# A change to a kernel

A Trainium2 kernel in Tile for eight cores. Each change is traced through the code before it is run; then its result is given, and at the end why.

## The inputs

From the reference program:

~~~python
D_MODEL = 1024
BATCH = 1
SEQ = 512
DEPTH = 2
N_EVEN = (DEPTH + 1) // 2
N_ODD = DEPTH // 2
EPS = 1e-6
N_MOD = 6
ATTN_WIDTH = D_MODEL // 2
HEAD_DIM = 64
N_HEADS = ATTN_WIDTH // HEAD_DIM
Q_PER_KV = 4
N_KV_HEADS = N_HEADS // Q_PER_KV
KV_WIDTH = N_KV_HEADS * HEAD_DIM
WINDOW = 128
BLOCK = 128
CONV_WIDTH = D_MODEL - ATTN_WIDTH
CONV_K = 3
IN_WIDTH = ATTN_WIDTH + 2 * KV_WIDTH + 3 * CONV_WIDTH
SPLITS = (ATTN_WIDTH,
          ATTN_WIDTH + KV_WIDTH,
          ATTN_WIDTH + 2 * KV_WIDTH,
          ATTN_WIDTH + 2 * KV_WIDTH + CONV_WIDTH,
          ATTN_WIDTH + 2 * KV_WIDTH + 2 * CONV_WIDTH)
MIX_OUT_WIDTH = ATTN_WIDTH + CONV_WIDTH
POOL_SIZES = (2, 4, 8, 16)
N_POOL_GROUPS = len(POOL_SIZES)
POOL_GROUP = D_MODEL // N_POOL_GROUPS
N_EXPERTS = 16
N_EXPERT_GROUPS = 4
EXPERTS_PER_GROUP = N_EXPERTS // N_EXPERT_GROUPS
TOP_K = 2
EXPERT_FF = 256
kernel_name = "hybrid_swa_conv_pool_grouped_moe_adaln"
_drawn_inputs = setup_float32
def setup_float32(seed: int = 0) -> dict:
    key = jax.random.key(0)
    ks = jax.random.split(key, 20)
    f32 = jnp.float32
    nrm = lambda k, shape, sc: jax.random.normal(k, shape, f32) * sc
    return {
        "x": nrm(ks[0], (BATCH, SEQ, D_MODEL), 1.0),
        "c": nrm(ks[1], (BATCH, D_MODEL), 1.0),
        "w_ada": nrm(ks[2], (DEPTH, D_MODEL, N_MOD * D_MODEL), 0.5 * D_MODEL ** -0.5),
        "b_ada": nrm(ks[3], (DEPTH, N_MOD * D_MODEL), 0.02),
        "norm_mix": 1.0 + nrm(ks[4], (DEPTH, D_MODEL), 0.05),
        "norm_ffn": 1.0 + nrm(ks[5], (DEPTH, D_MODEL), 0.05),
        "w_in": nrm(ks[6], (N_EVEN, D_MODEL, IN_WIDTH), D_MODEL ** -0.5),
        "w_out": nrm(ks[7], (N_EVEN, MIX_OUT_WIDTH, D_MODEL), MIX_OUT_WIDTH ** -0.5),
        "sinks": nrm(ks[8], (N_EVEN, N_HEADS), 0.5),
        "conv_w": nrm(ks[9], (N_EVEN, CONV_K, CONV_WIDTH), CONV_K ** -0.5),
        "w_pool": nrm(ks[10], (N_ODD, N_POOL_GROUPS, POOL_GROUP, POOL_GROUP), POOL_GROUP ** -0.5),
        "pool_scale": 1.0 + nrm(ks[11], (N_ODD, D_MODEL), 0.1),
        "w_router": nrm(ks[12], (D_MODEL, N_EXPERTS), D_MODEL ** -0.5),
        "b_router": nrm(ks[13], (N_EXPERTS,), 0.01),
        "w_gate": nrm(ks[14], (DEPTH, N_EXPERTS, D_MODEL, EXPERT_FF), D_MODEL ** -0.5),
        "w_up": nrm(ks[15], (DEPTH, N_EXPERTS, D_MODEL, EXPERT_FF), D_MODEL ** -0.5),
        "w_down": nrm(ks[16], (DEPTH, N_EXPERTS, EXPERT_FF, D_MODEL), EXPERT_FF ** -0.5),
        "norm_final": 1.0 + nrm(ks[17], (D_MODEL,), 0.05),
    }
def setup_float32(seed=0):
    import zlib
    import numpy as np
    out = dict(_drawn_inputs(seed))
    spreads = {}
    factors = {'sinks': 3.131}
    for name, (base, spread) in spreads.items():
        noise = np.random.default_rng([zlib.crc32(name.encode()), seed]).standard_normal(out[name].shape)
        drawn = base * np.exp(spread * noise) if base else spread * noise
        out[name] = __import__('jax').numpy.asarray(drawn.astype(out[name].dtype))
    for name, factor in factors.items():
        out[name] = (out[name] * factor).astype(out[name].dtype)
    return out
def setup_inputs():
    return {k: jnp.asarray(v).astype(jnp.bfloat16) for k, v in setup_float32(0).items()}
~~~

## The kernel

This version passes the check below. Parts that the changes do not touch are left out, as marked.

~~~python
from contextlib import ExitStack
import ml_dtypes
import numpy as np
import concourse.bass as bass
from concourse import mybir
BF = mybir.dt.bfloat16
F32 = mybir.dt.float32
I32 = mybir.dt.int32
U32 = mybir.dt.uint32
ALU = mybir.AluOpType
ACTF = mybir.ActivationFunctionType
X = mybir.AxisListType.X
GROUPS = [list(range(8))]
ALL8 = ("core_a", "core_b", "hbm")
EPS = 1e-6
NEG = -1.0e30
CAP = 32
ROUNDS = (0, 32)
PARTS = (((0,), (2,)), ((1,), (3,)), ((4, 5), (6, 7)))
FORCE = 0
SHARED = {"pay0": "s_pay0", "pay1": "s_pay1", "pay2": "s_pay2", "wada0": "s_wada", "wada1": "s_wada", "x": "s_x", "ysend": "s_x", "uT": "s_ut", "htok": "s_ut", "ht2": "s_ut",
          "hid": "s_hid", "junk1": "s_hid", "cu": "s_cu", "xh": "s_cu", "win": "s_win", "sqf": "s_win", "wins": "s_wins", "hn": "s_wins", "junk0": "s_h4", "h4": "s_h4",
          "cgs": "s_cgs", "h2": "s_cgs", "xoT": "s_h3", "h3": "s_h3", "sq": "s_sq", "hb": "s_hb", "gb": "s_gb",
          "fb_00": "s_cgs", "fb_01": "s_h3", "fb_mix": "s_cgs", "fb_10": "s_h4", "fb_11": "s_h3"}
def _order(tc, a, b, sync):
    cls = mybir.DependencyClass.Sync if sync else mybir.DependencyClass.NoSync
    tc.add_manual_dep(a.ins, b.ins.name, mybir.DependencyInfo(cls, mybir.DependencyReason.DATA), reason="order")
class _InOrder:
    def __init__(self, tc, engine):
        self.tc, self.engine, self.last, self.active = tc, engine, None, True
    def __getattr__(self, name):
        call = getattr(self.engine, name)
        def run(*args, **kw):
            inst = call(*args, **kw)
            if self.last is not None and self.active:
                _order(self.tc, inst, self.last, False)
            self.last = inst
            return inst
        return run
def input_shard_spec():
    return {
        "c": (None, ALL8),
        "w_ada": (None, ALL8, None),
        "w_gate": (None, ALL8, None, None),
        "w_up": (None, ALL8, None, None),
        "w_down": (None, ALL8, None, None),
    }
def _tables():
# ... lines 49 to 55 left out
    t["iotap"] = np.tile(slot.reshape(-1), (128, 1))
# ... lines 57 to 59 left out
    t["iotap2"] = np.tile(p2.reshape(-1), (128, 1))
    t["iota4"] = np.tile(np.arange(4), (128, 1))
    t["iota64"] = np.tile(np.arange(4) * 64, (128, 1))
    mlt = np.zeros((4, 4, 4))
    for j in range(4):
        for i in range(4):
            mlt[:, j, i] = 1.0 if i < j else 0.0
    t["mlt"] = np.tile(mlt.reshape(-1), (128, 1))
    e = np.zeros((128, 2, 128))
# ... lines 69 to 72 left out
    for k, v in t.items():
        off[k] = (o, o + v.shape[1])
        o += v.shape[1]
        cols.append(v)
    return off, np.concatenate(cols, 1).astype(ml_dtypes.bfloat16)
def _attn_bias():
    i = np.arange(128)[:, None]
    j = np.arange(256)[None, :]
    dist = i + 128 - j
    ok = (dist >= 0) & (dist < 128)
    out = np.zeros((8, 128, 256), np.float32)
    for h in range(8):
        out[h] = np.where(ok, dist * 2.0 ** (-(h + 1.0)), -NEG)
    return out.reshape(8 * 128, 256)
# ... lines 87 to 102 left out
def kernel(tc, ins, outs):
    nc = tc.nc
    G, SP = nc.gpsimd, nc.sync
    T, V, S = _InOrder(tc, nc.tensor), _InOrder(tc, nc.vector), _InOrder(tc, nc.scalar)
    GO = _InOrder(tc, nc.gpsimd)
    out = outs[0]
    with tc.sbuf_pool(name="sb", bufs=1) as sb, tc.sbuf_pool(name="wk", bufs=2) as wk, \
            tc.psum_pool(name="pb", bufs=5) as pb, tc.psum_pool(name="pm", bufs=3) as pm:
        seen = {}
        def st(shape, dt, name):
            k = seen.get(name, 0)
            seen[name] = k + 1
            return sb.tile(shape, dt, name="%s_%d" % (name, k), tag=SHARED.get(name, "%s@%d" % (name, k)))
        def big(shape, dt=F32):
            return pb.tile(shape, dt, name="big", tag="big")
        def small(shape, dt=F32):
            return pm.tile(shape, dt, name="small", tag="small")
        def after(a, b, sync=True):
            _order(tc, a, b, sync)
        queue = []
        def load(depth=3, gate=None, **kw):
            d = SP.dma_start(**kw)
            if queue:
                after(d, queue[-1], sync=False)
            if depth and len(queue) >= depth:
                after(d, queue[-depth])
            if gate is not None:
                after(d, gate)
            if depth:
                queue.append(d)
            return d
        ada_in = [st([128, 8, n], F32, "adaall") for n in (16, 32, 48)]
        cat = st([128, 8, 64], BF, "cat")
        rcv = [[st([128, 8, len(p[0] + p[1]), CAP], BF, "rcv") for p in PARTS] for _ in range(2)]
        grcv = [st([16, 8, CAP + 2], BF, "grcv") for _ in range(2)]
        yrcv = [[st([128, n], BF, "yr") for n in (1024, 512, 512)] for _ in range(2)]
        xhalo = st([128, 1024], BF, "xhalo")
        oall = [st([128, 8, 256], BF, "oall%d" % q) for q in range(2)]
        landing = ada_in + [cat] + rcv[0] + rcv[1] + grcv + yrcv[0] + yrcv[1] + [xhalo] + oall
        exch = {}
        def open_exchange(landing):
            own = ExitStack()
            exch["cc"] = own.enter_context(tc.collective(replica_groups=GROUPS, shared_outs=[t[:] for t in landing],
                                                         sems=len(landing)))
            exch["sems"] = list(exch["cc"].sems)
            return own
        def send(dst, src, **pattern):
            sem = exch["sems"].pop(0)
            inc = exch["cc"].remote_dma_broadcast_einops(dst, src, remote_sem=sem, **pattern)
            exch["cc"].wait_inc(sem, inc, acquire=[dst])
        main_exchange = open_exchange(landing)
        off, ctab = _tables()
        ctab_d = nc.inline_tensor(ctab, name="ctab")
        cb = st([128, ctab.shape[1] - 128], BF, "cb")
        ident_t = st([128, 128], BF, "ident")
        c_sb = st([128, 1], BF, "c")
        S.dma_start(out=c_sb[:], in_=ins["c"][0, :].rearrange("(p o) -> p o", o=1))
        S.dma_start(out=ident_t[:], in_=ctab_d[:, 0:128])
        x_sb = st([128, 4, 1024], BF, "x")
        wada0 = st([128, 6144], BF, "wada0")
        def ldx(i):
            load(20, out=x_sb[:, i, :], in_=ins["x"][0, i * 128:(i + 1) * 128, :])
        def ldada0(i, **kw):
            load(out=wada0[:, i * 1024:(i + 1) * 1024], in_=ins["w_ada"][0, :, i * 1024:(i + 1) * 1024], **kw)
# ... lines 167 to 178 left out
        for l in range(2):
            g8 = st([64, 8], F32, "gs8")
            V.memset(g8[:], NEG)
            gs8s.append(g8)
            gp_ = st([16, 8, CAP + 2], BF, "gpay")
            V.memset(gp_[:], 0.0)
            gpays.append(gp_)
        ldx(0)
        ldx(1)
        ldada0(0, depth=20)
        ldada0(1, depth=20)
        pid = SP.partition_id()
        kvh = SP.snap(pid // 4)
        ldx(2)
        ldx(3)
# ... lines 194 to 202 left out
        def ldwin(m, lo, o, gate=None):
            load(20, gate=gate, out=win[:, :, m, lo:lo + 64], in_=w_in[:, bass.ds(o, 64)].rearrange("(k p) c -> p k c", p=128))
        ldwin(0, 0, pid * 64)
        ldwin(1, 0, kvh * 64 + 512)
        ldwin(0, 64, pid * 64 + 768)
        ldwin(1, 64, pid * 64 + 1280)
        abias = st([128, 256], F32, "abias")
        sink = st([128, 1], BF, "sink")
# ... lines 211 to 214 left out
        def first_loads():
            ldwin(2, 0, kvh * 64 + 640, gate=part0_red[0])
            ldwin(2, 64, pid * 64 + 1792)
            bias_d = nc.inline_tensor(_attn_bias(), name="abias")
            load(0, out=abias[:], in_=bias_d[bass.ds(pid * 128, 128), :])
            load(0, out=sink[:], in_=ins["sinks"][0:1, bass.ds(pid, 1)].partition_broadcast(128).rearrange("p a b -> p (a b)"))
            load(0, out=convw[64:128, :], in_=ins["conv_w"][0][:, bass.ds(pid * 64, 64)].rearrange("k c -> c k"),
                 allow_slow_non_contiguous=True)
            for i in range(2, 6):
                ldada0(i)
            for r in range(0, 8, 2):
                if r == 6:
                    load(0, out=xo[:], in_=ins["x"][0][bass.ds(pid * 64, 64), :])
                for k in range(2):
                    load(4, out=wout[k * 64:(k + 1) * 64, r:r + 2, :],
# ... lines 230 to 236 left out
        def ldup(l, gate=None):
            for k in range(0, 8, 4):
                for e in range(2):
                    load(out=wg[:, l, e, k:k + 4], gate=gate,
                         in_=ins["w_gate"][l, e, k * 128:(k + 4) * 128, :].rearrange("(k p) f -> p k f", p=128))
                    gate = None
                    load(out=wu[:, l, e, k:k + 4], in_=ins["w_up"][l, e, k * 128:(k + 4) * 128, :].rearrange("(k p) f -> p k f", p=128))
        def lddown(l, gate=None):
            for e in range(2):
                for f in range(2):
                    load(out=wd[:, l, e, f], gate=gate, in_=ins["w_down"][l, e, f * 128:(f + 1) * 128, :])
                    gate = None
        def cbs(k, p=128):
            return cb[0:p, off[k][0] - 128:off[k][1] - 128]
        ident = ident_t[:]
        dummy = st([128, 1], F32, "dummy")
        S.activation(out=dummy[:], in_=zer[:, 0:1], func=ACTF.Tanh)
        def warm(n, w=512):
            if not T.active:
                return
            ps = small([128, 512])
            for _ in range(n):
                T.matmul(ps[:, 0:w], lhsT=zer[:, 0:128], rhs=zer[:, 0:w], start=True, stop=True)
        def rsqrt(dst, mean, on_pool=False):
            p = dst.shape[0]
            t = wk.tile([p, 1], F32, name="rs_t")
            (GO if on_pool else V).tensor_scalar(out=t[:], in0=mean, scalar1=EPS, scalar2=None, op0=ALU.add)
            GO.tensor_tensor(out=dst, in0=t[:], in1=mhalf[0:p, :], op=ALU.pow)
        cth = st([128, 1], F32, "cth")
        S.activation(out=cth[:], in_=c_sb[:], func=ACTF.Tanh, scale=0.5)
        cnd = st([128, 1], F32, "cnd")
        V.tensor_scalar(out=cnd[:], in0=cth[:], scalar1=0.5, scalar2=0.5, op0=ALU.mult, op1=ALU.add)
        cnd2 = st([128, 1], F32, "cnd2")
        V.tensor_tensor(out=cnd2[:], in0=cnd[:], in1=c_sb[:], op=ALU.mult)
        chl = st([128, 2], BF, "chl")
        V.tensor_copy(chl[:, 0:1], cnd2[:])
        V.tensor_tensor(out=chl[:, 1:2], in0=cnd2[:], in1=chl[:, 0:1], op=ALU.subtract)
        warm(10)
        mod = st([128, 96], F32, "mod")
        badaT = st([128, 96], F32, "badaT")
        gam = st([128, 48], F32, "gam")
        part0_red = []
        def ada_part(k, l, w, c0, c1):
            n = c1 - c0
            ps = small([128, n, 2])
            for i in range(n):
                T.matmul(ps[:, i, :], lhsT=w[:, (c0 + i) * 128:(c0 + i + 1) * 128], rhs=chl[:], start=True, stop=True)
            part = st([128, n], F32, "adap")
            part0_red.append(V.tensor_reduce(out=part[:], in_=ps[:], axis=X, op=ALU.add))
            return part
        def ada_join(k, l, c0, c1):
            msl = mod[:, l * 48 + c0:l * 48 + c1]
            V.tensor_reduce(out=msl, in_=ada_in[k][:].rearrange("p r n -> p n r"), axis=X, op=ALU.add)
            V.tensor_tensor(out=msl, in0=msl, in1=badaT[:, l * 48 + c0:l * 48 + c1], op=ALU.add)
        def md(l, j):
            return mod[:, l * 48 + j * 8:l * 48 + j * 8 + 8]
        def scale_of(l, j, gcol, name):
            t = st([128, 8], F32, name)
            V.scalar_tensor_tensor(out=t[:], in0=md(l, j), scalar=1.0, in1=gam[:, gcol:gcol + 8], op0=ALU.add, op1=ALU.mult)
            return t
        ss0 = st([128, 4], F32, "ss0")
# ... lines 298 to 300 left out
        def moments(i):
            q = wk.tile([128, 2], F32, name="half_ss")
            if i < 3:
                if i % 2 == 0:
                    junk = st([128, 1024], BF, "junk0")
                    S.activation(out=junk[:], in_=x_sb[:, i, :], func=ACTF.Square, scale=1.0 / 32, accum_out=ss0[:, i:i + 1])
                else:
                    junk = st([128, 1024], BF, "junk1")
                    V.tensor_tensor_reduce(out=junk[:], in0=x_sb[:, i, :], in1=x_sb[:, i, :], scale=1.0 / 1024, scalar=0.0,
                                           op0=ALU.mult, op1=ALU.add, accum_out=ss0[:, i:i + 1])
            else:
                junk = st([128, 1024], BF, "junk0")
                S.activation(out=junk[:, 0:512], in_=x_sb[:, i, 0:512], func=ACTF.Square, scale=1.0 / 32, accum_out=q[:, 0:1])
# ... lines 314 to 316 left out
                GO.tensor_tensor(out=ss0[:, i:i + 1], in0=q[:, 0:1], in1=q[:, 1:2], op=ALU.add)
            rsqrt(rstd0[:, i:i + 1], ss0[:, i:i + 1], on_pool=True)
        def xtile(i):
            V.tensor_scalar(out=diag[:, i, :], in0=ident, scalar1=rstd0[:, i:i + 1], scalar2=None, op0=ALU.mult)
            pss = []
            for hf in range(2):
                ps = big([128, 4, 128])
                for k in range(4):
                    dt = hf * 4 + k
                    T.matmul(ps[:, k, :], lhsT=x_sb[:, i, dt * 128:(dt + 1) * 128], rhs=diag[:, i, :], start=True, stop=True)
                pss.append(ps)
            return pss
        def xput(i, pss):
            for hf in range(2):
                o = uT[:, hf * 4:hf * 4 + 4, i * 128:(i + 1) * 128]
                (V.tensor_copy(o, pss[hf][:]) if hf else S.copy(out=o, in_=pss[hf][:]))
        moments(0)
        moments(1)
# ... lines 335 to 338 left out
        part0 = ada_part(0, 0, wada0, 0, 16)
        send(ada_in[0][:], part0[:], repeat="R p f -> S p R f")
        first_loads()
        xput(1, p1)
# ... lines 343 to 345 left out
        T.transpose(tpb[:], rowsB[:], ident[0:48, 0:48])
        warm(3)
        p2 = xtile(2)
        warm(2)
        moments(3)
        S.copy(out=badaT[:], in_=tpa[:])
        S.copy(out=gam[:], in_=tpb[:])
        ada_join(0, 0, 0, 16)
        a1_0 = scale_of(0, 1, 0, "a1_0")
        b1b = st([128, 8], BF, "b1b")
        V.tensor_copy(b1b[:], md(0, 0))
        p3 = xtile(3)
        xput(2, p2)
        wins = st([128, 8, 3, 128], BF, "wins")
        def scale_win(lo, hi):
            for dt in range(8):
                if dt % 2 == 0:
                    V.tensor_scalar(out=wins[:, dt, lo:hi], in0=win[:, dt, lo:hi], scalar1=a1_0[:, dt:dt + 1], scalar2=None, op0=ALU.mult)
                else:
                    S.activation(out=wins[:, dt, lo:hi], in_=win[:, dt, lo:hi], func=ACTF.Copy, scale=a1_0[:, dt:dt + 1])
        scale_win(0, 2)
# ... lines 367 to 375 left out
        V.tensor_scalar(out=nqb[:], in0=pbp[:, 0:1], scalar1=-0.125, scalar2=None, op0=ALU.mult)
# ... lines 377 to 406 left out
        def project(hh, m):
# ... lines 408 to 414 left out
            elif m == 1:
                V.tensor_scalar(out=kT[:, c0:c1], in0=ps[0:64, :], scalar1=pbs[0:64, 1:2], scalar2=None, op0=ALU.add)
                S.activation(out=cgs[64:128, c0:c1], in_=ps[64:128, :], func=ACTF.Identity, bias=pbs[64:128, 1:2])
            else:
                S.activation(out=vT[:, c0:c1], in_=ps[0:64, :], func=ACTF.Identity, bias=pbs[0:64, 2:3])
            return ps
        def conv_in(hh, ps):
            c0, c1 = hh * 256, hh * 256 + 256
            V.scalar_tensor_tensor(out=cu[64:128, 2 + c0:2 + c1], in0=ps[64:128, :], scalar=pbs[64:128, 2:3],
                                   in1=cgs[64:128, c0:c1], op0=ALU.add, op1=ALU.mult)
        def conv_out(hh):
            c0, c1 = hh * 256, hh * 256 + 256
            ps = big([128, 256])
            for k in range(3):
                T.matmul(ps[:], lhsT=diagc[:, k, :], rhs=cu[:, c0 + k:c1 + k], start=(k == 0), stop=(k == 2))
            return ps
        def gate_conv(hh, ps):
            c0, c1 = hh * 256, hh * 256 + 256
            V.tensor_tensor(out=catT[64:128, c0:c1], in0=ps[64:128, :], in1=bgs[64:128, c0:c1], op=ALU.mult)
        prob = {}
        def scores(b):
            k0 = 0 if b else 128
            ps = big([128, 256])
            T.matmul(ps[:, k0:], lhsT=qT[:, b * 128:(b + 1) * 128], rhs=kT[:, (b - 1) * 128 + k0:(b + 1) * 128],
                     start=True, stop=True)
            s = scb[b % 2]
            V.tensor_tensor_reduce(out=s[:, k0:256], in0=ps[:, k0:], in1=abias[:, k0:], scale=1.0, scalar=nsink[:, 0:1],
                                   op0=ALU.add, op1=ALU.min, accum_out=nmx[:, b:b + 1])
            p = st([128, 257], BF, "prob")
            S.activation(out=p[:, k0:], in_=s[:, k0:], func=ACTF.Exp, scale=-1.0, bias=nmx[:, b:b + 1],
                         accum_out=sm[:, b:b + 1])
            prob[b] = p
        def values(hh):
            sl = slice(2 * hh, 2 * hh + 2)
            psv = small([128, 2, 64], BF)
            for i, b in enumerate((2 * hh, 2 * hh + 1)):
                T.transpose(psv[:, i, :], vT[:, b * 128:(b + 1) * 128], ident[0:64, 0:64])
            S.copy(out=vtok[:, sl, :], in_=psv[:])
        def normalise(b):
            k0 = 0 if b else 128
            V.reciprocal(out=rden[:, b:b + 1], in_=sm[:, b:b + 1])
            pn = st([128, 256], BF, "pn")
            V.tensor_scalar(out=pn[:, k0:], in0=prob[b][:, k0:256], scalar1=rden[:, b:b + 1], scalar2=None, op0=ALU.mult)
            prob[b] = pn
        def weigh_in(hh):
            for b in (2 * hh, 2 * hh + 1):
                k0 = 0 if b else 128
                pn = prob[b]
                pt = small([128, 256], BF)
                if b:
                    T.transpose(pt[:, 0:128], pn[:, 0:128], ident)
                T.transpose(pt[:, 128:256], pn[:, 128:256], ident)
                pT = wk.tile([128, 256], BF, name="pT")
                (V.tensor_copy(pT[:, k0:], pt[:, k0:]) if b % 2 else S.copy(out=pT[:, k0:], in_=pt[:, k0:]))
                prob[b] = pT
        def weigh_out(hh):
            pss = []
            for b in (2 * hh, 2 * hh + 1):
                pT = prob[b]
                ov = small([64, 128])
                if b:
                    T.matmul(ov[:], lhsT=vtok[:, b - 1, :], rhs=pT[:, 0:128], start=True, stop=False)
                T.matmul(ov[:], lhsT=vtok[:, b, :], rhs=pT[:, 128:256], start=(b == 0), stop=True)
                pss.append(ov)
            return pss
        def gather(hh, pss):
            for i, b in enumerate((2 * hh, 2 * hh + 1)):
                S.copy(out=catT[0:64, b * 128:(b + 1) * 128], in_=pss[i][:])
# ... lines 483 to 509 left out
        part1 = ada_part(1, 0, wada0, 16, 48)
        send(cat[:], catT[:].rearrange("p (s t) -> p s t", s=8), rearrange="R p S f -> S p R f")
        send(ada_in[1][:], part1[:], repeat="R p f -> S p R f")
        def moe_consts(l):
            a2 = scale_of(l, 4, 16 + 8 * l, "a2")
            w = st([128, 8, 16], F32, "wrp")
            GO.tensor_tensor(out=w[:], in0=wr_f[:], in1=a2[:].unsqueeze(2).to_broadcast([128, 8, 16]), op=ALU.mult)
            mc[l] = [a2, w, None]
        def moe_bias_in(l):
            b2 = st([128, 8, 2], BF, "b2hl")
            V.tensor_copy(b2[:, :, 0], md(l, 3))
            mc[l][2] = b2
        def moe_bias_rest(l):
            b2 = mc[l][2]
            V.tensor_tensor(out=b2[:, :, 1], in0=md(l, 3), in1=b2[:, :, 0], op=ALU.subtract)
        def moe_bias(l):
            b2 = mc[l][2]
            ps = big([64, 16])
            for dt in range(8):
                for j in range(2):
                    T.matmul(ps[:], lhsT=b2[:, dt, j:j + 1].to_broadcast([128, 64]), rhs=wr_b[:, dt, :],
                             start=(dt == 0 and j == 0), stop=(dt == 7 and j == 1))
            mc[l][2] = ps
        def moe_bias_out(l):
            k = st([64, 16], F32, "cst")
            V.tensor_copy(k[:], mc[l][2][:])
            mc[l][2] = k
        mc = {}
        xoT = st([128, 8, 64], F32, "xoT")
        for hf in range(2):
# ... lines 540 to 543 left out
            S.copy(out=xoT[:, hf * 4:hf * 4 + 4, :], in_=ps[:])
        warm(1)
        ada_join(1, 0, 16, 48)
        def square(h, sq, hf, cast):
            hs = h[:, hf * 4:hf * 4 + 4, :]
            S.activation(out=sq[:, hf * 4:hf * 4 + 4], in_=hs, func=ACTF.Square, scale=1.0 / 32)
        def residual(ps2, base, gcol, name, cast=True, hooks=()):
            h = st([128, 8, 64], F32, name)
            sq = None if cast is None else st([128, 8, 64], BF, "sq" if cast else "sqf")
            hb = st([128, 8, 64], BF, "hb") if cast else None
            hooks = list(hooks)
            def hook():
                if hooks:
                    hooks.pop(0)()
            for hf in range(2):
                t = wk.tile([128, 4, 64], F32, name="res_t")
                V.tensor_tensor(out=t[:], in0=ps2[hf][:], in1=gcol[:, hf * 4:hf * 4 + 4].unsqueeze(2).to_broadcast([128, 4, 64]), op=ALU.mult)
                hook()
                V.tensor_tensor(out=h[:, hf * 4:hf * 4 + 4, :], in0=t[:], in1=base[:, hf * 4:hf * 4 + 4, :], op=ALU.add)
                hook()
                if sq is not None:
                    square(h, sq, hf, cast)
            if cast:
                for hf in range(2):
                    S.copy(out=hb[:, hf * 4:hf * 4 + 4, :], in_=h[:, hf * 4:hf * 4 + 4, :])
            return h, sq, hb
        def token_rstd(sq, name):
            warm(3)
            ps = small([64, 1])
            for dt in range(8):
                T.matmul(ps[:], lhsT=sq[:, dt, :], rhs=onesc, start=(dt == 0), stop=(dt == 7))
            r = st([64, 1], F32, name + "r")
            rsqrt(r[:], ps[:])
            return r
        def to_tokens(hb):
            pair = []
            for hf in range(2):
                ps = small([64, 4, 128], BF)
                for k in range(4):
                    T.transpose(ps[:, k, :], hb[:, hf * 4 + k, :], ident)
                pair.append(ps)
            return pair
        def moe(l, h, sq, hb, mid=None, tail=None, n_warm=0, base=None, end=None):
# ... lines 587 to 589 left out
            def logit(dt):
                T.matmul(raw[:], lhsT=h[:, dt, :], rhs=wrp[:, dt, :], start=(dt == 0), stop=(dt == 7))
            def power(dt):
                T.matmul(msq[:], lhsT=sq[:, dt, :], rhs=onesc, start=(dt == 0), stop=(dt == 7))
            warm(2)
            for dt in range(4):
                logit(dt)
            for dt in range(4):
                power(dt)
            if l == 0 and T.active:
                moe_bias(0)
            logit(4)
            for dt in range(4, 8):
                power(dt)
            logit(5)
            logit(6)
            logit(7)
            rstd = st([64, 1], F32, "rstd")
            if l == 0 and T.active:
                moe_bias_out(0)
            rsqrt(rstd[:], msq[:])
            cst = mc[l][2]
            lg = st([64, 16], F32, "lg")
            V.scalar_tensor_tensor(out=lg[:], in0=raw[:], scalar=rstd[:, 0:1], in1=cst[:], op0=ALU.mult, op1=ALU.add)
            th = st([64, 16], F32, "th")
            th_i = S.activation(out=th[:], in_=lg[:], func=ACTF.Tanh, scale=0.5)
            htok = st([64, 1024], BF, "htok")
            pst = to_tokens(hb)
            S.copy(out=htok[:, 0:512], in_=pst[0][:].rearrange("p a b -> p (a b)"))
            S.copy(out=htok[:, 512:1024], in_=pst[1][:].rearrange("p a b -> p (a b)"))
            warm(14, 128)
            bi = st([64, 16], F32, "bi")
            V.scalar_tensor_tensor(out=bi[:], in0=th[:], scalar=0.5, in1=br_h[:], op0=ALU.mult, op1=ALU.add)
            b3 = bi[:].rearrange("p (g j) -> p g j", g=4)
            bi_i = b3.unsqueeze(2).to_broadcast([64, 4, 4, 4])
            bi_j = b3.unsqueeze(3).to_broadcast([64, 4, 4, 4])
            pair = st([64, 4, 16], F32, "pair")
            V.tensor_tensor(out=pair[:].rearrange("p g (j i) -> p g j i", j=4), in0=bi_i, in1=bi_j, op=ALU.add)
            gs8 = gs8s[l]
            offd = pair[:, :, 1:16].rearrange("p g (a b) -> p g a b", a=3)[:, :, :, 0:4]
            V.tensor_reduce(out=gs8[:, 0:4], in_=offd, axis=mybir.AxisListType.XY, op=ALU.max)
            mx8 = st([64, 8], F32, "mx8")
            V.max(out=mx8[:], in_=gs8[:])
            ix8 = st([64, 8], U32, "ix8")
            V.max_index(out=ix8[:], in_max=mx8[:], in_values=gs8[:])
            oh = st([64, 4], BF, "oh")
            V.tensor_tensor(out=oh[:], in0=cbs("iota4", 64), in1=ix8[:, 0:1].to_broadcast([64, 4]), op=ALU.is_equal)
            cum = small([64, 4])
            T.matmul(cum[:], lhsT=cbs("ones", 1), rhs=cbs("iota64", 1), start=True, stop=False)
            T.matmul(cum[:], lhsT=cbs("upper", 64), rhs=oh[:], start=False, stop=True)
            slot = st([64, 1], F32, "slot")
            sj = st([64, 4], F32, "sj")
            V.tensor_tensor_reduce(out=sj[:], in0=cum[:], in1=oh[:], scale=1.0, scalar=0.0, op0=ALU.mult, op1=ALU.add,
                                   accum_out=slot[:])
            if base is not None:
                V.tensor_scalar(out=slot[:], in0=slot[:], scalar1=-1.0 * base, scalar2=None, op0=ALU.add)
            Pr = st([64, 128], BF, "Pr")
            V.tensor_scalar(out=Pr[:], in0=cbs("iotap", 64), scalar1=slot[:, 0:1], scalar2=rstd[:, 0:1],
                            op0=ALU.is_equal, op1=ALU.mult)
            warm(5, 128)
            where = {}
            for dts, n in (((0,), 1), ((2,), 1), ((1, 4, 5), 3), ((3, 6, 7), 3)):
# ... lines 652 to 654 left out
            for dt in (0, 2, 1, 3, 4, 6, 5, 7):
                T.matmul(where[dt], lhsT=htok[:, dt * 128:(dt + 1) * 128], rhs=Pr[:], start=True, stop=True)
            for part, (vdts, sdts) in enumerate(PARTS):
                n = len(vdts)
                py = st([128, 8, 2 * n, CAP], BF, "pay%d" % part)
                mine = []
                for k, dt in [(k + n * e, d[k]) for k in range(n) for e, d in enumerate((vdts, sdts))]:
                    o = py[:, :, k, :].rearrange("p (g h) s -> p g h s", g=4)
                    i_ = where[dt].rearrange("p (g s) -> p g s", g=4).unsqueeze(2).to_broadcast([128, 4, 2, 32])
                    if k < n:
                        mine.append(V.tensor_scalar(out=o, in0=i_, scalar1=a2[:, dt:dt + 1], scalar2=md(l, 3)[:, dt:dt + 1],
                                                    op0=ALU.mult, op1=ALU.add))
                    else:
                        act = S.activation(out=o, in_=i_, func=ACTF.Identity, scale=a2[:, dt:dt + 1],
                                           bias=md(l, 3)[:, dt:dt + 1])
                        for v in mine:
                            tc.declare_no_dep(act.ins, v.ins, reason="other columns of the payload")
                            tc.declare_no_dep(v.ins, act.ins, reason="other columns of the payload")
                send(rcv[l][part][:].rearrange("p r n s -> p r (n s)"), py[:].rearrange("p r n s -> p r (n s)"),
                     rearrange="R p S f -> S p R f")
            gt = st([64, 4, 4, 4], F32, "gt")
# ... lines 676 to 678 left out
            P = st([64, 128], BF, "P")
# ... lines 680 to 682 left out
            V.tensor_scalar(out=P2[:].rearrange("p b n -> p (b n)"), in0=cbs("iotap2", 64), scalar1=slot[:, 0:1], scalar2=None,
                            op0=ALU.is_equal)
            rank = st([64, 16], F32, "rank")
            V.tensor_reduce(out=rank[:].rearrange("p (g j) -> p g j", g=4), in_=gt[:], axis=X, op=ALU.add)
            scs = st([64, 16], F32, "scs")
            GO.tensor_scalar(out=scs[:], in0=th[:], scalar1=0.5, scalar2=0.5, op0=ALU.mult, op1=ALU.add)
            gsel = st([64, 16], F32, "gsel")
            V.scalar_tensor_tensor(out=gsel[:], in0=rank[:], scalar=2.0, in1=scs[:], op0=ALU.is_lt, op1=ALU.mult)
            gsg = st([64, 4, 4], F32, "gsg")
            V.tensor_tensor(out=gsg[:], in0=gsel[:].rearrange("p (g j) -> p g j", g=4),
# ... lines 693 to 700 left out
            V.tensor_scalar(out=g4b[:], in0=g4[:], scalar1=grd[:, 0:1], scalar2=None, op0=ALU.mult)
            warm(n_warm, 128)
            hps = [big([128, 2, 256]) for _ in range(4)]
            def up(part, ef):
                e, f = ef // 2, ef % 2
                for q, w in enumerate((wg, wu)):
                    for k, dt in enumerate(PARTS[part][0] + PARTS[part][1]):
                        mm = T.matmul(hps[ef][:, q, :], lhsT=w[:, l, e, dt, f * 128:(f + 1) * 128], rhs=rcv[l][part][:, :, k, :],
                                      start=(dt == 0 and q == 0), stop=(dt == 7 and q == 1))
                return mm
# ... lines 711 to 715 left out
            for hh in range(2):
                T.matmul(gp[:, hh, :], lhsT=g4b[:, 2 * hh:2 * hh + 2], rhs=P[:], start=True, stop=True)
            load_ = small([4, 1])
            T.matmul(load_[:], lhsT=oh[:], rhs=onesc[0:64], start=True, stop=True)
            pt2 = small([128, 2, 64], BF)
            for b in range(2):
# ... lines 722 to 726 left out
            PT = st([128, 2, 64], BF, "PT")
            S.copy(out=PT[:], in_=pt2[:])
            send(grcv[l][:], gpay[:], rearrange="R p S f -> S p R f")
            if mid:
                mid(start)
            for ef in range(1, 4):
                up(1, ef)
            up(2, 0)
            gbp = small([128, 2, 256])
            for j in range(2):
                T.matmul(gbp[:, j, :], lhsT=cbs("esel", 2)[:, j * 128:(j + 1) * 128], rhs=grcv[l][0:2, :, 0:CAP], start=True, stop=True)
            gb = st([128, 2, 256], BF, "gb")
            S.copy(out=gb[:], in_=gbp[:])
            hid = st([128, 4, 2, 8, 16], BF, "hid")
            for ef in range(4):
# ... lines 742 to 744 left out
                tg = wk.tile([128, 256], F32, name="tg")
                S.activation(out=tg[:], in_=ps[:, 0, :], func=ACTF.Tanh, scale=0.5)
                bb = wk.tile([128, 256], BF, name="bb")
                V.tensor_tensor(out=bb[:], in0=ps[:, 1, :], in1=gb[:, ef // 2, :], op=ALU.mult)
                aa = wk.tile([128, 256], BF, name="aa")
# ... lines 750 to 753 left out
            ysend = st([128, 2, 1024], BF, "ysend")
            def down(b, ps, c0, c1, ef):
                T.matmul(ps[:], lhsT=hid[:, ef, b].rearrange("p r s -> p (r s)"), rhs=wd[:, l, ef // 2, ef % 2, c0:c1],
                         start=(ef == 0), stop=(ef == 3))
            yps = [big([128, 512]) for _ in range(2)]
            for efs in ((0, 1, 2), (3,)):
                for n in range(2):
                    for ef in efs:
                        down(0, yps[n], n * 512, n * 512 + 512, ef)
            S.copy(out=ysend[:, 0, 512:1024], in_=yps[1][:])
            V.tensor_copy(ysend[:, 0, 0:512], yps[0][:])
            send(yrcv[l][0][:], ysend[:, 0, :], rearrange="R (S s) f -> S (R s) f")
            cols = ((0, 512), (512, 768), (768, 1024))
            yps = [big([128, c1 - c0]) for c0, c1 in cols]
            for ps, (c0, c1) in zip(yps, cols):
                for ef in range(4):
                    down(1, ps, c0, c1, ef)
            V.tensor_copy(ysend[:, 1, 0:512], yps[0][:])
            send(yrcv[l][1][:], ysend[:, 1, 0:512], rearrange="R (S s) f -> S (R s) f")
            S.copy(out=ysend[:, 1, 512:768], in_=yps[1][:])
            V.tensor_copy(ysend[:, 1, 768:1024], yps[2][:])
            send(yrcv[l][2][:], ysend[:, 1, 512:1024], rearrange="R (S s) f -> S (R s) f")
            if tail:
                tail()
            warm(3)
            res = []
            for hf in range(2):
                ps = big([128, 4, 64])
                for k in range(4):
                    dt = hf * 4 + k
                    for b in range(2):
                        src = yrcv[l][1 + hf][:, k * 128:(k + 1) * 128] if b else yrcv[l][0][:, dt * 128:(dt + 1) * 128]
                        mm = T.matmul(ps[:, k, :], lhsT=src, rhs=PT[:, b, :],
                                 start=(b == 0), stop=(b == 1))
                res.append(ps)
            if end:
                end(mm)
            return res
        mixps = []
        first = None
        for hf in range(2):
            ps = big([128, 4, 64])
            for k in range(4):
                dt = hf * 4 + k
                for r in range(8):
                    mm = T.matmul(ps[:, k, :], lhsT=wout[:, r, dt * 128:(dt + 1) * 128], rhs=cat[:, r, :],
                                  start=(r == 0), stop=(r == 7))
                    first = first or mm
            mixps.append(ps)
        ldup(0, first)
        wada1 = st([128, 6144], BF, "wada1")
        wpool = st([128, 8, 256], BF, "wpool")
        pool_d = nc.inline_tensor(_pool_tables(), name="ptab")
        ptab = st([128, 2, 4, 64], BF, "ptab")
        def later_loads(gate):
            lddown(0, gate)
            for i in range(6):
                load(out=wada1[:, i * 1024:(i + 1) * 1024], in_=ins["w_ada"][1, :, i * 1024:(i + 1) * 1024])
            for i in range(2):
                load(out=wpool[:, i * 4:i * 4 + 4], in_=ins["w_pool"][0, i * 2:i * 2 + 2].rearrange("g (c p) e -> p (g c) e", p=128))
            load(0, out=ptab[:].rearrange("p a g t -> p (a g t)"), in_=pool_d[bass.ds(pid * 128, 128), :])
        def layer1_ada():
            part = ada_part(2, 1, wada1, 0, 48)
            send(ada_in[2][:], part[:], repeat="R p f -> S p R f")
        h1, sq1, hb1 = residual(mixps, xoT, md(0, 2), "h1", hooks=(lambda: moe_consts(0), lambda: moe_bias_in(0),
                                                                    lambda: moe_bias_rest(0)))
        def last_loads(gate):
            ldup(1, gate)
            lddown(1)
        h2, sq2, hb2 = residual(moe(0, h1, sq1, hb1, mid=later_loads, tail=layer1_ada, n_warm=22, end=last_loads), h1, md(0, 5), "h2")
        psg = st([128, 8], F32, "psg")
        a1_1_t = []
        def pool_mix(sq2, hb2):
            if T.active:
                ada_join(2, 1, 0, 48)
            rs1 = token_rstd(sq2, "p1")
            if T.active:
                a1_1_t.append(scale_of(1, 1, 8, "a1_1"))
                V.tensor_tensor(out=psg[:], in0=gam[:, 40:48], in1=md(1, 2), op=ALU.mult)
                moe_consts(1)
                moe_bias_in(1)
                moe_bias_rest(1)
            a1_1 = a1_1_t[0]
            pst2 = to_tokens(hb2)
            if T.active:
                moe_bias(1)
            xh = st([64, 1024], BF, "xh")
            pv = [p[:].rearrange("p a b -> p (a b)") for p in pst2]
            ht2 = st([64, 1024], BF, "ht2")
            V.tensor_scalar(out=xh[32:64, 0:512], in0=pv[0][32:64], scalar1=rs1[32:64, 0:1], scalar2=None, op0=ALU.mult)
            S.activation(out=xh[32:64, 512:1024], in_=pv[1][32:64], func=ACTF.Copy, scale=rs1[32:64, 0:1])
            V.tensor_copy(ht2[:, 0:512], pv[0])
            S.copy(out=ht2[:, 512:1024], in_=pv[1])
            warm(4)
            send(xhalo[:], xh[48:64, :], repeat="R p f -> S (R p) f")
            Mr = st([64, 256], BF, "Mr")
            V.tensor_scalar(out=Mr[:], in0=ptab[0:64, 0].rearrange("p g t -> p (g t)"), scalar1=rs1[:, 0:1], scalar2=None, op0=ALU.mult)
            pooled = st([128, 8, 64], BF, "pooled")
            pps = [big([128, 4, 64]) for _ in range(2)]
            for dt in range(8):
                g = dt // 2
                T.matmul(pps[dt // 4][:, dt % 4, :], lhsT=ht2[:, dt * 128:(dt + 1) * 128], rhs=Mr[:, g * 64:(g + 1) * 64],
                         start=(dt % 4 == 0), stop=False)
            if T.active:
                moe_bias_out(1)
                warm(2)
            for dt in range(8):
                g = dt // 2
                T.matmul(pps[dt // 4][:, dt % 4, :], lhsT=xhalo[:, dt * 128:(dt + 1) * 128], rhs=ptab[:, 1, g, :], start=False,
                         stop=(dt % 4 == 3))
            for hf in range(2):
                V.tensor_tensor(out=pooled[:, hf * 4:hf * 4 + 4, :], in0=pps[hf][:],
                                in1=a1_1[:, hf * 4:hf * 4 + 4].unsqueeze(2).to_broadcast([128, 4, 64]), op=ALU.mult)
            plps = []
            for hf in range(2):
                ps = big([128, 4, 64])
                for k in range(4):
                    dt = hf * 4 + k
                    g = dt // 2
                    for cc_ in range(2):
                        T.matmul(ps[:, k, :], lhsT=wpool[:, 2 * g + cc_, (dt % 2) * 128:(dt % 2 + 1) * 128], rhs=pooled[:, 2 * g + cc_, :],
                                 start=(cc_ == 0), stop=(cc_ == 1))
                plps.append(ps)
            return plps
        h3, sq3, hb3 = residual(pool_mix(sq2, hb2), h2, psg, "h3")
        h4, sq4, hb4 = residual(moe(1, h3, sq3, hb3, n_warm=22), h3, md(1, 5), "h4", cast=False)
        def finish(h4, sq4):
            hn = st([128, 4, 2, 64], F32, "hn")
            for q in range(2):
                V.tensor_tensor(out=hn[:, q * 2:q * 2 + 2].rearrange("p k c t -> p c k t"),
                                in0=h4[:].rearrange("p (c k) t -> p c k t", c=2)[:, :, q * 2:q * 2 + 2],
                                in1=gam[:, 32:40].rearrange("p (c k) -> p c k", c=2)[:, :, q * 2:q * 2 + 2].unsqueeze(3).to_broadcast([128, 2, 2, 64]),
                                op=ALU.mult)
            rps = small([128, 1])
            for dt in range(8):
                for c in range(2):
                    T.matmul(rps[c * 64:(c + 1) * 64, :], lhsT=sq4[:, dt, :], rhs=onesc, start=(dt == 0), stop=(dt == 7))
            rsf = st([128, 1], F32, "rsf")
            rsqrt(rsf[:], rps[:])
            tps = []
            for q in range(2):
                ps = big([128, 2, 128])
                for k in range(2):
                    T.transpose(ps[:, k, :], hn[:, q * 2 + k].rearrange("p c t -> p (c t)"), identf[:])
                tps.append(ps)
            for q in range(2):
                ps = tps[q]
                o = st([128, 256], BF, "otk")
                i_ = ps[:].rearrange("p a b -> p (a b)")
                if q == 0:
                    V.tensor_scalar(out=o[:], in0=i_, scalar1=rsf[:, 0:1], scalar2=None, op0=ALU.mult)
                else:
                    S.activation(out=o[:], in_=i_, func=ACTF.Copy, scale=rsf[:, 0:1])
                send(oall[q][:], o[:], repeat="R p f -> S p R f")
            for q in range(2):
                for c in range(2):
                    (SP if c else S).dma_start(
                        out=out[0][:, c * 512 + q * 256:c * 512 + q * 256 + 256].rearrange("(r p) f -> p r f", r=8),
                        in_=oall[q][c * 64:(c + 1) * 64])
        finish(h4, sq4)
        fps = small([1, 8])
        for l in range(2):
            T.matmul(fps[:], lhsT=onesc[0:4], rhs=grcv[l][0:4, :, CAP], start=(l == 0), stop=(l == 1))
        fsum = st([1, 1], F32, "fsum")
        V.tensor_reduce(out=fsum[:], in_=fps[:], axis=X, op=ALU.add)
        flag = st([1, 1], I32, "flag")
        V.tensor_copy(flag[:], fsum[:])
        main_exchange.close()
        full = nc.values_load(flag[:], min_val=0, max_val=128, skip_runtime_bounds_check_because="a count of groups")
        for eng in (T, V, S, GO):
            eng.active = False
        seen.clear()
        with tc.If(full > FORCE):
            h, sq, hb = h1, None, None
            for l in range(2):
                if l == 1:
                    with open_exchange([xhalo]):
                        plps = pool_mix(sq, hb)
                        h, sq, hb = residual(plps, h, psg, "fb_mix")
                else:
                    sq = st([128, 8, 64], BF, "sq")
                    hb = st([128, 8, 64], BF, "hb")
                    for hf in range(2):
                        square(h, sq, hf, True)
                        S.copy(out=hb[:, hf * 4:hf * 4 + 4, :], in_=h[:, hf * 4:hf * 4 + 4, :])
                acc = h
                for rd, base in enumerate(ROUNDS):
                    with open_exchange(rcv[l] + [grcv[l]] + yrcv[l]):
                        seen.clear()
                        ps2 = moe(l, h, sq, hb, base=base)
                        last_round = rd == len(ROUNDS) - 1
                        nm = "fb_%d%d" % (l, rd)
                        if last_round and l == 1:
                            acc, sqn, hbn = residual(ps2, acc, md(l, 5), nm, cast=False)
                        elif last_round:
                            acc, sqn, hbn = residual(ps2, acc, md(l, 5), nm)
                        else:
                            acc, _, _ = residual(ps2, acc, md(l, 5), nm, cast=None)
                h, sq, hb = acc, sqn, hbn
            seen.clear()
            with open_exchange(oall):
                finish(h, sq)
~~~

## The check

Each version is built for the chip and then run in the instruction-level simulator with its race detector on. The run must end, and the outputs must be finite and agree with the reference within bounds. A version can fail by a data race, a semaphore race, a deadlock, NaN or inf, wrong values, a read of memory that it has not written, or a refusal by the build. The simulator fills memory that was never written with NaN and refuses most reads of bytes that still belong to an earlier tile. Tile gives a tile its slot at its first write; tiles of one tag take their slots in the order in which the code first writes them, while other ready work may be reordered; a deadlock over slots is found when the kernel is built.

## Change 1, to the kernel above

~~~diff
--- before.py
+++ after.py
@@ -3,6 +3,8 @@
 import numpy as np
 import concourse.bass as bass
 from concourse import mybir
+from concourse.libnrt import PhysicalAddress, get_dma_mask_from_physical
+from concourse.replica_groups import logical_to_physical_core_id
 BF = mybir.dt.bfloat16
 F32 = mybir.dt.float32
 I32 = mybir.dt.int32
@@ -617,7 +619,7 @@
             pst = to_tokens(hb)
             S.copy(out=htok[:, 0:512], in_=pst[0][:].rearrange("p a b -> p (a b)"))
             S.copy(out=htok[:, 512:1024], in_=pst[1][:].rearrange("p a b -> p (a b)"))
-            warm(14, 128)
+            warm(20 if l else 14, 128)
             bi = st([64, 16], F32, "bi")
             V.scalar_tensor_tensor(out=bi[:], in0=th[:], scalar=0.5, in1=br_h[:], op0=ALU.mult, op1=ALU.add)
             b3 = bi[:].rearrange("p (g j) -> p g j", g=4)
@@ -775,7 +777,8 @@
             send(yrcv[l][2][:], ysend[:, 1, 512:1024], rearrange="R (S s) f -> S (R s) f")
             if tail:
                 tail()
-            warm(3)
+            else:
+                warm(3)
             res = []
             for hf in range(2):
                 ps = big([128, 4, 64])
@@ -820,7 +823,7 @@
         def last_loads(gate):
             ldup(1, gate)
             lddown(1)
-        h2, sq2, hb2 = residual(moe(0, h1, sq1, hb1, mid=later_loads, tail=layer1_ada, n_warm=22, end=last_loads), h1, md(0, 5), "h2")
+        h2, sq2, hb2 = residual(moe(0, h1, sq1, hb1, mid=later_loads, tail=layer1_ada, n_warm=20, end=last_loads), h1, md(0, 5), "h2")
         psg = st([128, 8], F32, "psg")
         a1_1_t = []
         def pool_mix(sq2, hb2):
@@ -876,8 +879,21 @@
                 plps.append(ps)
             return plps
         h3, sq3, hb3 = residual(pool_mix(sq2, hb2), h2, psg, "h3")
-        h4, sq4, hb4 = residual(moe(1, h3, sq3, hb3, n_warm=22), h3, md(1, 5), "h4", cast=False)
-        def finish(h4, sq4):
+        h4, sq4, hb4 = residual(moe(1, h3, sq3, hb3, n_warm=20), h3, md(1, 5), "h4", cast=False)
+        def gather_on_first(srcs):
+            sems = [exch["sems"].pop(0) for _ in srcs]
+            for arm in tc.SwitchCoreId([mybir.EngineType.Pool]):
+                rank = arm.logical % 8
+                cores = [logical_to_physical_core_id(arm.logical - rank + r, arm.node_id_4) for r in range(8)]
+                dst = PhysicalAddress.from_phys(cores[0])
+                masks = [get_dma_mask_from_physical(c, cores[0]) for c in cores]
+                for sem, q, src in zip(sems, range(2), srcs):
+                    exch["cc"].remote_dma(oall[q][:, rank, :], src[:], remote_sem=sem, pid=dst.pnc, routing_id=dst.rid,
+                                          dma_engine_mask=masks[rank])
+                if rank == 0:
+                    for sem, q in zip(sems, range(2)):
+                        exch["cc"].wait_inc(sem, sum(m.bit_count() for m in masks), acquire=[oall[q][:]])
+        def finish(h4, sq4, alone=True):
             hn = st([128, 4, 2, 64], F32, "hn")
             for q in range(2):
                 V.tensor_tensor(out=hn[:, q * 2:q * 2 + 2].rearrange("p k c t -> p c k t"),
@@ -896,6 +912,7 @@
                 for k in range(2):
                     T.transpose(ps[:, k, :], hn[:, q * 2 + k].rearrange("p c t -> p (c t)"), identf[:])
                 tps.append(ps)
+            os_ = []
             for q in range(2):
                 ps = tps[q]
                 o = st([128, 256], BF, "otk")
@@ -904,7 +921,11 @@
                     V.tensor_scalar(out=o[:], in0=i_, scalar1=rsf[:, 0:1], scalar2=None, op0=ALU.mult)
                 else:
                     S.activation(out=o[:], in_=i_, func=ACTF.Copy, scale=rsf[:, 0:1])
-                send(oall[q][:], o[:], repeat="R p f -> S p R f")
+                os_.append(o)
+                if not alone:
+                    send(oall[q][:], o[:], repeat="R p f -> S p R f")
+            if alone:
+                gather_on_first(os_)
             for q in range(2):
                 for c in range(2):
                     (SP if c else S).dma_start(
@@ -952,4 +973,4 @@
                 h, sq, hb = acc, sqn, hbn
             seen.clear()
             with open_exchange(oall):
-                finish(h, sq)
+                finish(h, sq, False)
~~~

### Trace

1. The diff, hunk by hunk.
   - Imports add `PhysicalAddress`, `get_dma_mask_from_physical` and `logical_to_physical_core_id`.
   - `warm(20 if l else 14, 128)` changes the matmul count in one `small` PSUM tile.
   - `warm(3)` before the return product now runs only when `tail` is empty, so one `small` tile disappears in layer 0.
   - Both `n_warm` values go from 22 to 20.
   - `gather_on_first` takes two semaphores and sends each rank's `otk` tile into one column block of `oall[q]` on the first core.
   - `finish` gains `alone=True`. The list `os_` collects both tiles, and the old broadcast runs only when `alone` is false.
   - The fallback passes `False`.

2. Warm counts. `warm` allocates one tile, `ps = small([128, 512])`, and each trip writes `ps[:, 0:w]` with `start=True, stop=True`. For w=128 the output is 512 bytes per partition, within one 2 KiB bank. In layer 1, trips 0, 10 and 19 all overwrite the same columns, and nothing reads them. The operands `zer[:, 0:128]` and `zer[:, 0:w]` are the ones already used. No accumulation group spans a warm call in the same tile, so the count alters time only.

3. The removed `warm(3)`. Could a PSUM wait or slot depend on it? In layer 0 the tail is `layer1_ada`, whose `ada_part(2, 1, wada1, 0, 48)` takes `small([128, 48, 2])`: 48·2·4 = 384 bytes, one bank. It is read by the `tensor_reduce` into `part`. The products after it use `big`, with five slots. The removed tile had no reader, so its release held back nothing but its own slot. One fewer request in a three-slot ring cannot add a cyclic wait. The later `warm(3)` in `token_rstd` takes its own tile. In the fallback `tail` is None, and `warm` returns at `if not T.active`.

4. Lifetimes of `otk`. `st([128, 256], BF, "otk")` is called for q=0 and q=1, giving tags `otk@0` and `otk@1`. They are different buffers, so deferring both sends until `os_` is full overwrites nothing. For q=0 the writer is `V.tensor_scalar`; for q=1 it is `S.activation`. Both precede the `remote_dma` that reads `src[:]`. On the fallback path `seen.clear()` makes the names repeat, on the same tags as before.

5. Shapes and addresses. `oall[q]` is [128, 8, 256] bf16. `oall[q][:, rank, :]` is [128, 256], the same as `src[:]`. Rank 0 writes columns 0 to 255, rank 3 writes 768 to 1023, and rank 7 writes 1792 to 2047. These are disjoint, with partitions 0 to 127 in dim 0. The old pattern `"R p f -> S p R f"` put sender R at the same index, so the layout on core 0 is unchanged.

6. Semaphore count. Can rank 0 pass its wait early? `sems` supplies one semaphore for q=0 and another for q=1. All arms name the pair in the same order, through `zip(sems, range(2), srcs)`. Rank r sends with `dma_engine_mask=masks[r]`, and rank 0 waits for `sum(m.bit_count() for m in masks)`. If each participating engine posts one increment, the total is reached only when all eight transfers are complete. With, say, four bits in each mask that would be 32. The Trainium skill's DMA page says each participating engine's last descriptor is a strongly ordered semaphore write that lands after its data, and that only the full count means all data has landed. The two q streams do not share a semaphore, which avoids that page's hazard of one stream filling the other's count. Whether `remote_dma` counts exactly one per mask bit is not printed.

7. Semaphore supply. `sems=len(landing)` gives one per landing tile, and `oall` contributes two. Previously the two sends popped one each; now the list comprehension pops two. The pop happens once, outside the arms, so the arms do not drain the list.

8. Waiting order. The arms run on Pool only. Rank 0 issues its own two sends before its waits. Ranks 1 to 7 send without a `wait_inc`. No rank waits for core 0 to finish, so there is no cycle. The acquire names `oall[q][:]`, so the output DMAs on SP and ACT have a tracked producer on core 0. The Switch sits after the writers of `otk` and before the readers of `oall`.

9. The output DMAs. They remain outside any rank test: `out=out[0][...]`, `in_=oall[q][c * 64:(c + 1) * 64]`. On core 0 all eight blocks have been received. On cores 1 to 7 no printed line writes local `oall`: every arm's destination is `cores[0]`. Those cores therefore copy never-written bytes, NaN in the simulator, to their own `out`. Is that a failure? It depends on whether the check takes `out` from every core or from the first, and on whether a plain DMA of such bytes is refused. The bytes belong to no earlier tile, since `oall0@0` and `oall1@0` are unshared tags. The output convention is not printed. Core 0's result is complete, and the name `gather_on_first` shows reliance on that core alone. This remains an open risk.

10. Fallback. `finish(h, sq, False)` runs inside `open_exchange(oall)`, with two semaphores and two `send` calls. Each send pops one and waits on every rank, so there all cores receive everything. `main_exchange.close()` comes before it, and the flag derives from `grcv`, which every rank receives, so all ranks take the same branch.

11. Weighing. The warm edits, tile lifetimes and block indices close on printed lines. The riskiest new access is the read of `oall` by the output DMAs. On core 0 it is closed by `wait_inc(sem, sum(...), acquire=[oall[q][:]])`. On the other seven cores it is unclosed, and matters if their copies are read or their loads refused; in that case the failure would be a never-written read or NaN. The forecast is a pass, with that as the main doubt.

Verdict before the run: it passes the check (chance of passing: 62 in 100).

### Result

The version read memory that it had not written, or went out of bounds.

~~~text
concourse.bass_interp.WorkerFailure: Worker process crashed during simulation: 2 (exit code 1), 4 (exit code 1), 5 (exit code 1), 6 (exit code 1), 7 (exit code 1), 8 (exit code 1)
Worker 2 raised RuntimeError: Attempt to read data for sbuf tensor oall0_0_125 (id: 25) accessed memory that's uninitialized
(The other workers' errors are in this exception's `raised`, and on stderr.)
~~~

## Trying a fix

Step 9 found it: Worker 2 is refused its read of oall0_0_125, which is oall[0], in the ungated output DMAs; the push fills cores[0] only. One cure is to run the stores solely where data arrives: in the rank-0 arm on Pool, the Switch's only engine.

~~~diff
--- before.py
+++ after.py
@@ -894,4 +894,8 @@
                     for sem, q in zip(sems, range(2)):
                         exch["cc"].wait_inc(sem, sum(m.bit_count() for m in masks), acquire=[oall[q][:]])
+                        for c in range(2):
+                            G.dma_start(
+                                out=out[0][:, c * 512 + q * 256:c * 512 + q * 256 + 256].rearrange("(r p) f -> p r f", r=8),
+                                in_=oall[q][c * 64:(c + 1) * 64])
         def finish(h4, sq4, alone=True):
             hn = st([128, 4, 2, 64], F32, "hn")
@@ -927,4 +931,5 @@
             if alone:
                 gather_on_first(os_)
+                return
             for q in range(2):
                 for c in range(2):
~~~

Cores 1 to 7 no longer read oall on the main path, and the rank-0 stores wait for that arm's announced count. The fallback broadcasts first and keeps its stores on every core. The new risks are an out left unwritten on seven cores, if the check compares it, four Pool DMAs inside an arm, and a hidden mismatch between the mask bits and the real increments. A pass is somewhat likelier than not. Chance of passing: 66 in 100.

The patched version passed the check.

The run confirms that the check accepts stores made by rank 0 alone on the main path and that the announced totals serve the reads there; the patched version was not run on a chip. The patch cures the fault. The four main-path stores leave the SP and ACT queues for Pool's, which gives up issuing from two engines. The fallback keeps its stores on every core and needs no mending.

## Why change 1 failed

The rule is the check's own: a plain DMA may not read never-written SBUF bytes, whatever becomes of the value. In the passing kernel `send(oall[q][:], o[:], repeat="R p f -> S p R f")` filled every core's `oall`, and its `wait_inc` held the output DMAs until the blocks had arrived.

On a chip (not run) rank 0's result in the failing version would likely be right, and other ranks would store leftover bytes into their own `out`; nothing printed shows that this harms a run whose result is rank 0's.

The trace in hindsight. Step 9 reached the fault and let it go. It states that "no printed line writes local `oall`" on cores 1 to 7 and that they "copy never-written bytes", then makes failure depend on whether `out` is taken from every core and on whether a plain DMA of such bytes is refused. The first does not matter, and the check answers the second: it lists a read of unwritten memory as a failure in itself. The unguarded output block, set beside `dst = PhysicalAddress.from_phys(cores[0])`, which every arm sends to, settled it before the run. Step 11 repeats the error by calling the read a doubt. The patched version passes with `out` stored on the main path by rank 0 alone.

Step 8 rightly takes the output DMAs' order on core 0 from the acquire, but it treats rank 0's waits as steps that Pool runs, with the sends issued "before its waits". `wait_inc` by default executes nothing on Pool; it makes that core's later accesses of the `acquire=` buffers wait for the count. After the join they wait for the largest count over the arms. The conclusion for core 0 stands, but on the other ranks the join pads the count up to that total, so that wait could not supply data. In the patched version the stores stand inside the rank-0 arm and wait for that arm's own count.

To carry over. When an exchange that filled a buffer on every core becomes one that fills it on one core, check each later read that still runs on all cores: who writes those bytes there. Whether the value is used does not matter to a checker that refuses the read itself.
